# A change to a kernel

A Trainium2 kernel in Tile for eight cores. Each change is traced through the code before it is run; then its result is given, and at the end why.

## The inputs

From the reference program:

~~~python
D_MODEL = 2048
BATCH = 1
SEQ = 256
DEPTH = 1
MIX_WIDTH = D_MODEL
CONV_WIDTH = MIX_WIDTH // 2
CONV_GROUPS = 8
CONV_K = 3
ATTN_WIDTH = MIX_WIDTH - CONV_WIDTH
N_DIFF_HEADS = 8
DIFF_DK = ATTN_WIDTH // N_DIFF_HEADS // 2
DIFF_DV = 2 * DIFF_DK
FFN_DIM = 5632
Q_BLOCK = 128
EPS = 1e-6
IN_COLS = 3 * CONV_WIDTH + 3 * ATTN_WIDTH
kernel_name = "hybrid_conv_diffattn_macaron_block"
_drawn_inputs = setup_float32
def setup_float32(seed: int = 0) -> dict:
    key = jax.random.key(0)
    ks = jax.random.split(key, 20)
    f32 = jnp.float32
    def w(k, shape, fan_in):
        return jax.random.normal(k, shape, f32) * fan_in ** -0.5
    def gain(k, shape):
        return 1.0 + 0.05 * jax.random.normal(k, shape, f32)
    return {
        "x": jax.random.normal(ks[0], (BATCH, SEQ, D_MODEL), f32),
        "ffn1_norm": gain(ks[1], (DEPTH, D_MODEL)),
        "ffn1_w_gate": w(ks[2], (DEPTH, D_MODEL, FFN_DIM), D_MODEL),
        "ffn1_w_up": w(ks[3], (DEPTH, D_MODEL, FFN_DIM), D_MODEL),
        "ffn1_w_down": w(ks[4], (DEPTH, FFN_DIM, D_MODEL), FFN_DIM),
        "mix_norm": gain(ks[5], (DEPTH, D_MODEL)),
        "w_in": w(ks[6], (DEPTH, D_MODEL, IN_COLS), D_MODEL),
        "conv_w": w(ks[7], (DEPTH, CONV_K, CONV_WIDTH), CONV_K),
        "lambda_q1": 0.1 * jax.random.normal(ks[8], (DEPTH, DIFF_DK), f32),
        "lambda_k1": 0.1 * jax.random.normal(ks[9], (DEPTH, DIFF_DK), f32),
        "lambda_q2": 0.1 * jax.random.normal(ks[10], (DEPTH, DIFF_DK), f32),
        "lambda_k2": 0.1 * jax.random.normal(ks[11], (DEPTH, DIFF_DK), f32),
        "subln_w": gain(ks[12], (DEPTH, DIFF_DV)),
        "w_out": w(ks[13], (DEPTH, MIX_WIDTH, D_MODEL), MIX_WIDTH),
        "ffn2_norm": gain(ks[14], (DEPTH, D_MODEL)),
        "ffn2_w_gate": w(ks[15], (DEPTH, D_MODEL, FFN_DIM), D_MODEL),
        "ffn2_w_up": w(ks[16], (DEPTH, D_MODEL, FFN_DIM), D_MODEL),
        "ffn2_w_down": w(ks[17], (DEPTH, FFN_DIM, D_MODEL), FFN_DIM),
        "final_norm": gain(ks[18], (D_MODEL,)),
    }
def setup_float32(seed=0):
    import zlib
    import numpy as np
    out = dict(_drawn_inputs(seed))
    spreads = {}
    factors = {'lambda_k1': 8.0, 'lambda_q2': 8.0, 'subln_w': 2.925, 'ffn2_norm': 3.661}
    for name, (base, spread) in spreads.items():
        noise = np.random.default_rng([zlib.crc32(name.encode()), seed]).standard_normal(out[name].shape)
        drawn = base * np.exp(spread * noise) if base else spread * noise
        out[name] = __import__('jax').numpy.asarray(drawn.astype(out[name].dtype))
    for name, factor in factors.items():
        out[name] = (out[name] * factor).astype(out[name].dtype)
    return out
def setup_inputs():
    return {k: jnp.asarray(v).astype(jnp.bfloat16) for k, v in setup_float32(0).items()}
~~~

## The kernel

This version passes the check below.

~~~python
import ml_dtypes
import numpy as np
from concourse import mybir
import concourse.bass as bass
ALL = [list(range(8))]
A8 = ("core_a", "core_b", "hbm")
F32 = mybir.dt.float32
BF = mybir.dt.bfloat16
I32 = mybir.dt.int32
ACTF = mybir.ActivationFunctionType
ALU = mybir.AluOpType
AX = mybir.AxisListType
ENG = mybir.EngineType
EPS = 1e-6
D = 2048
NK = 16
FF = 704
def input_shard_spec():
    return {
        "ffn1_w_gate": (None, None, A8),
        "ffn1_w_up": (None, None, A8),
        "ffn1_w_down": (None, A8, None),
        "w_in": (None, None, "core_a"),
        "w_out": (None, None, A8),
        "ffn2_w_gate": (None, None, A8),
        "ffn2_w_up": (None, None, A8),
        "ffn2_w_down": (None, None, A8),
    }
def _const_tables():
    t = np.zeros((128, 272), np.float32)
    t[:, 0:128] = np.eye(128)
    for p in range(128):
        t[p, 128 + p % 16] = 1.0
    q = np.arange(128)[:, None]
    k = np.arange(128)[None, :]
    t[:, 144:272] = np.where(k <= q, 0.0, -1e30)
    m = np.zeros((8, 128, 2), np.float32)
    m[:4, :, 0] = 1.0
    m[4:, :, 1] = 1.0
    return t.astype(ml_dtypes.bfloat16), m
class Event:
    def __init__(self):
        self.time = None
class Emitter:
    def __init__(self):
        self.t = 0.0
        self.c = 0.0
        self.eng = {}
        self.procs = []
        self.n = 0
    def spawn(self, gen, prio, at=None):
        self.n += 1
        self.procs.append([prio, self.n, self.t if at is None else at, gen])
    def prio(self, v):
        self.cur[0] = v
    def left(self, more=0.0):
        return max(0.0, self.c + more - self.t)
    def run(self):
        while self.procs:
            def wake(p):
                if isinstance(p[2], Event):
                    return None if p[2].time is None else p[2].time
                return p[2]
            known = [(wake(p), p) for p in self.procs if wake(p) is not None]
            ready = [p for w, p in known if w <= self.t + 1e-9]
            if not ready:
                self.t = min(w for w, _ in known)
                continue
            p = min(ready, key=lambda p: (p[0], p[1]))
            self.c = self.t
            self.cur = p
            try:
                v = next(p[3])
            except StopIteration:
                self.procs.remove(p)
                continue
            p[2] = v if isinstance(v, Event) else self.t + v
class Timed:
    def __init__(self, em, eng, key, fixed, per):
        self.em, self.engine, self.key, self.fixed, self.per = em, eng, key, fixed, per
        em.eng[key] = 0.0
    def __getattr__(self, name):
        f = getattr(self.engine, name)
        def call(*a, **kw):
            r = f(*a, **kw)
            o = a[0] if a else kw["out"]
            if name == "tensor_reduce":
                o = a[1]
            n = 1
            for d in list(o.shape)[1:]:
                n *= int(d)
            em = self.em
            end = max(em.c + 0.12, em.eng[self.key]) + self.fixed + n * self.per
            em.eng[self.key] = em.c = end
            return r
        return call
HOP = 2.35
def kernel(tc, ins, outs):
    nc = tc.nc
    out = outs[0]
    em = Emitter()
    V = Timed(em, nc.vector, "V", 0.065, 1 / 960)
    S = Timed(em, nc.scalar, "S", 0.1, 1 / 1220)
    G, T = nc.gpsimd, nc.tensor
    tab_np, msk_np = _const_tables()
    tab_d = nc.inline_tensor(tab_np, name="ctab")
    msk_d = nc.inline_tensor(msk_np, name="cmsk")
    pid_s = nc.sync.partition_id()
    pid_g = nc.gpsimd.partition_id()
    def sync_after(later, earlier):
        tc.add_manual_dep(later.ins, earlier.ins.name,
                          mybir.DependencyInfo(mybir.DependencyClass.Sync, mybir.DependencyReason.DATA),
                          reason="dma pacing")
    with (
        tc.sbuf_pool(name="wp", bufs=1) as wp,
        tc.sbuf_pool(name="cp", bufs=1) as cp,
        tc.sbuf_pool(name="ap", bufs=1) as ap,
        tc.sbuf_pool(name="sp", bufs=2) as sp,
        tc.psum_pool(name="pp", bufs=3) as pp,
        tc.manual_schedule(engines={ENG.PE, ENG.Activation, ENG.DVE, ENG.Pool, ENG.SP}),
    ):
        def bank(h, name):
            print("PRED", name, round(em.t, 2))
            return pp.tile([128, 512], F32, tag=f"g{h}", name=name)
        def bank_bf(h, name):
            return pp.tile([128, 1024], BF, tag=f"g{h}", name=name)
        def obank(name):
            print("PRED", name, round(em.t, 2))
            return pp.tile([128, 512], F32, tag="o", name=name, bufs=2)
        def mm(o, lhsT, rhs, n, start, stop):
            T.matmul(o, lhsT=lhsT, rhs=rhs, start=start, stop=stop, skip_group_check=True)
            em.t += max(n, 50) / 1950.0
            em.c = em.t + 0.05
        def tr(o, in_, idn):
            T.transpose(o, in_, idn)
            em.t += 128 / 1950.0
            em.c = em.t + 0.05
        def hop():
            return em.left(HOP + (0.9 if clock[0] > em.c else 0.0))
        def until(t):
            return max(0.0, t - em.t)
        warm = cp.tile([128, 512], BF, name="warm")
        nc.vector.memset(warm[:], 0.0)
        tab = cp.tile([128, 272], BF, name="tab")
        vec1 = cp.tile([16, 128], BF, name="vec1")
        nc.scalar.dma_start(out=tab[:], in_=tab_d[:, :])
        nc.scalar.dma_start(out=vec1[:], in_=ins["ffn1_norm"][0].rearrange("(a b) -> a b", b=128))
        nc.scalar.preload_act_table(ACTF.Exp)
        ident = tab[:, 0:128]
        sel1 = tab[:, 128:144]
        cmask = tab[:, 144:272]
        big = [ap.tile([128, 6144], BF, name=f"big{h}") for h in range(2)]
        x_sb = [cp.tile([128, D], BF, name=f"x{h}") for h in range(2)]
        rcv = [big[h][:, 2048:4096] for h in range(2)]
        yag = [big[h][:, 2048:4096].rearrange("p (r f) -> p r f", r=8) for h in range(2)]
        hag1 = [big[h][:, 4096:6144].rearrange("p (r f) -> p r f", r=8) for h in range(2)]
        aag = [big[h][:].rearrange("p (r f) -> p r f", r=8) for h in range(2)]
        fin_t = [ap.tile([128, 8, 129], F32, name=f"fin{h}") for h in range(2)]
        hag2 = [fin_t[h][:, :, 0:128].bitcast(BF) for h in range(2)]
        xin = ins["x"]
        for c in range(2):
            nc.sync.dma_start(out=x_sb[0][:, 1024 * c:1024 * c + 1024], in_=xin[0, 0:128, 1024 * c:1024 * c + 1024])
        pace = []
        arrive = {}
        clock = [1.6]
        def wload(out_ap, in_ap, nbytes, key=None, depth=3):
            d = nc.sync.dma_start(out=out_ap, in_=in_ap)
            if len(pace) >= depth + 6:
                sync_after(d, pace[-depth])
            pace.append(d)
            clock[0] += nbytes / 330e3
            if key is not None:
                arrive[key] = clock[0] + 1.0
            return d
        def load_gu(f, first=False):
            wg = ins[f + "_w_gate"][0].rearrange("(k p) c -> p k c", p=128)
            wu = ins[f + "_w_up"][0].rearrange("(k p) c -> p k c", p=128)
            tiles = []
            for i in range(8):
                w = wp.tile([128, 2, 2, FF], BF, tag=f"gu{i}", name=f"gu{i}_{f}")
                wload(w[:, :, 0, :], wg[:, 2 * i:2 * i + 2, :], 128 * 2 * FF * 2)
                wload(w[:, :, 1, :], wu[:, 2 * i:2 * i + 2, :], 128 * 2 * FF * 2, (f, "gu", i))
                tiles.append(w)
                if i == 0 and first:
                    nc.sync.dma_start(out=x_sb[1][:], in_=xin[0, 128:256, :])
                    clock[0] += 1.6
            return tiles
        clock[0] += 1.6
        gu1 = load_gu("ffn1", True)
        vecs = cp.tile([128, 128], BF, name="vecs")
        nc.vector.memset(vecs[:], 0.0)
        nc.gpsimd.dma_start(out=vecs[0:16, :], in_=ins["mix_norm"][0].rearrange("(a b) -> a b", b=128))
        nc.gpsimd.dma_start(out=vecs[16:18, :],
                            in_=ins["ffn2_norm"][0, bass.ds(pid_g * 256, 256)].rearrange("(i b) -> i b", b=128))
        nc.gpsimd.dma_start(out=vecs[18:19, :], in_=ins["subln_w"][:, :])
        for k in range(3):
            nc.gpsimd.dma_start(out=vecs[20 + 2 * k:22 + 2 * k, :],
                                in_=ins["conv_w"][0, k, bass.ds((pid_g % 4) * 256, 256)].rearrange("(i b) -> i b", b=128))
        selown = cp.tile([128, 16], BF, name="selown")
        nc.gpsimd.dma_start(out=selown[:], in_=tab_d[:, bass.ds(pid_g * 16, 16)])
        msk = cp.tile([128, 2], F32, name="msk")
        nc.gpsimd.dma_start(out=msk[:], in_=msk_d[bass.ds(pid_g, 1), :, :].rearrange("a p c -> (a p) c"))
        lamv = cp.tile([128, 4, 64], BF, name="lamv")
        for i, n in enumerate(["lambda_q1", "lambda_k1", "lambda_q2", "lambda_k2"]):
            nc.gpsimd.dma_start(out=lamv[:, i, :], in_=ins[n][:, :].to_broadcast([128, 64]))
        gfin = cp.tile([128, 256], BF, name="gfin")
        nc.gpsimd.dma_start(out=gfin[:],
                            in_=ins["final_norm"][bass.ds(pid_g * 256, 256)].unsqueeze(0).to_broadcast([128, 256]))
        wd1_t = wp.tile([128, 6, D], BF, tag="wd", name="wd1")
        wdv = ins["ffn1_w_down"][0]
        for k in range(6):
            n = 128 if k < 5 else 64
            wload(wd1_t[0:n, k, :], wdv[128 * k:128 * k + n, :], n * D * 2, ("wd1", k))
        win = wp.tile([128, 4, 4, 3, 256], BF, name="win")
        wi_v = ins["w_in"][0].rearrange("(kk k p) (j c) -> kk p k j c", p=128, k=4, j=3)
        off = nc.sync.snap((pid_s % 4) * 256)
        for j in range(3):
            for kk in range(4):
                wload(win[:, kk, :, j, :], wi_v[kk, :, :, j, bass.ds(off, 256)], 128 * 4 * 256 * 2, ("win", j))
        wo = wp.tile([128, 16, 256], BF, name="wo")
        wov = ins["w_out"][0].rearrange("(k p) c -> p k c", p=128)
        for i in range(2):
            wload(wo[:, 8 * i:8 * i + 8, :], wov[:, 8 * i:8 * i + 8, :], 128 * D * 2, ("wo", i))
        late = {}
        def load_wd2():
            w = wp.tile([128, 8, 6, 256], BF, tag="wd", name="wd2")
            v = ins["ffn2_w_down"][0]
            for r in range(8):
                wload(w[:, r, 0:5, :], v[r * FF:r * FF + 640, :].rearrange("(c p) n -> p c n", p=128), 128 * 5 * 512)
            wload(w[0:64, :, 5, :], v.rearrange("(r q) n -> q r n", q=FF)[640:704, :, :], 64 * 8 * 512, ("wd2", 0))
            return w
        ones_f = cp.tile([128, 128], F32, name="ones_f")
        nc.vector.memset(ones_f[:], 1.0)
        g1T = cp.tile([128, 16], F32, name="g1T")
        epsD = cp.tile([128, 1], F32, name="epsD")
        nc.vector.memset(epsD[:], EPS)
        gT = cp.tile([128, 32], F32, name="gT")
        sel25 = cp.tile([128, 16], BF, name="sel25")
        qz = [ap.tile([128, 2, 2, 128], BF, name=f"qz{h}") for h in range(2)]
        aT1 = [ap.tile([128, 6, 128], BF, tag=f"aT{h}", name=f"aT_{h}") for h in range(2)]
        for h in range(2):
            G.memset(qz[h][:], 0.0)
            G.memset(aT1[h][64:128, 5, :], 0.0)
        kT = ap.tile([128, 2, 256], BF, name="kT")
        u = ap.tile([128, 2, 258], BF, name="u")
        G.memset(u[:], 0.0)
        v_sb = [ap.tile([128, 2, 128], BF, name=f"v{h}") for h in range(2)]
        rB = {(n, h): ap.tile([128, 128], F32, name=f"rB_{n}{h}") for n in ("x", "f1", "mx") for h in range(2)}
        rc = {(n, h): ap.tile([128, 1], F32, name=f"rc_{n}{h}") for n in ("x", "mx") for h in range(2)}
        ssr = [ap.tile([8, 128], F32, name=f"ssr{h}") for h in range(2)]
        x2 = [ap.tile([128, 2, 128], F32, name=f"x2_{h}") for h in range(2)]
        xtok = [ap.tile([128, 256], F32, name=f"xtok{h}") for h in range(2)]
        xres = [ap.tile([128, 8, 2, 16], F32, name=f"xres{h}") for h in range(2)]
        def warmup(n):
            wb = obank("warm_ps")
            for i in range(n):
                T.matmul(wb[:, 0:256], lhsT=warm[:, 0:128], rhs=warm[:, 0:256], start=True, stop=True, skip_group_check=True)
        warmup(12)
        def load_g1():
            ps = bank_bf(1, "ps_vec1")
            T.transpose(ps[:, 0:16], vec1[:], ident[0:16, 0:16])
            V.tensor_copy(g1T[:], ps[:, 0:16])
        def rsqrt(dst, src, n, p, w, nm):
            xs = sp.tile([128, 16], F32, tag="nr_x", name=f"nrx_{nm}")[0:p, 0:w]
            t = sp.tile([128, 16], F32, tag="nr_t", name=f"nrt_{nm}")[0:p, 0:w]
            V.tensor_scalar(xs, src, 1.0 / n, EPS, op0=ALU.mult, op1=ALU.add)
            yield em.left()
            V.tensor_scalar(dst.bitcast(I32), xs.bitcast(I32), -0.5, float(0x5F3759DF), op0=ALU.mult, op1=ALU.add)
            yield em.left()
            for _ in range(2):
                V.tensor_tensor(t, dst, dst, op=ALU.mult)
                yield em.left()
                V.scalar_tensor_tensor(t, t, -0.5, xs, op0=ALU.mult, op1=ALU.mult)
                yield em.left()
                V.scalar_tensor_tensor(dst, t, 1.5, dst, op0=ALU.add, op1=ALU.mult)
                yield em.left()
        gmix = cp.tile([128, NK, 16], F32, name="gmix")
        lr = cp.tile([128, 8], F32, name="lr")
        nlam = cp.tile([128, 1], F32, name="nlam")
        subl = cp.tile([128, 1], F32, name="subl")
        cdiag = cp.tile([128, 3, 2, 128], BF, name="cdiag")
        identf = cp.tile([128, 128], F32, name="identf")
        def late_consts():
            ps = pp.tile([128, 1024], BF, tag="o", name="ps_vec", bufs=2)
            T.transpose(ps[:, 0:128], vecs[:], ident)
            V.tensor_copy(gT[:], ps[:, 0:32])
            V.tensor_copy(gmix[:], gT[:, 0:16].unsqueeze(2).to_broadcast([128, NK, 16]))
            lp = sp.tile([128, 2, 64], F32, name="lp", bufs=1)
            V.tensor_tensor(lp[:, 0, :], lamv[:, 0, :], lamv[:, 1, :], op=ALU.mult)
            V.tensor_tensor(lp[:, 1, :], lamv[:, 2, :], lamv[:, 3, :], op=ALU.mult)
            V.tensor_reduce(lr[:, 0:2], lp[:], axis=AX.X, op=ALU.add)
            S.activation(lr[:, 2:4], lr[:, 0:2], ACTF.Exp)
            V.tensor_scalar(nlam[:], lr[:, 3:4], lr[:, 2:3], -0.2, op0=ALU.subtract, op1=ALU.add)
            V.tensor_scalar(subl[:], gT[:, 18:19], msk[:, 1:2], 0.8, op0=ALU.mult, op1=ALU.mult)
            for k in range(3):
                for i in range(2):
                    V.tensor_scalar(cdiag[:, k, i, :], ident, gT[:, 20 + 2 * k + i:21 + 2 * k + i], msk[:, 0:1],
                                    op0=ALU.mult, op1=ALU.mult)
            V.tensor_copy(identf[:], ident)
            V.tensor_scalar(sel25[:], sel1, 0.25, None, op0=ALU.mult)
        rbev = {(n, h): Event() for n in ("x", "f1", "mx", "tok") for h in range(2)}
        def spread(n, h):
            dg = sp.tile([128, 128], F32, tag="dgf", name=f"dgf_{n}{h}")
            V.tensor_scalar(dg[:], ident, rc[(n, h)][:, 0:1], None, op0=ALU.mult)
            yield em.left()
            b = obank(f"sp_{n}{h}")
            mm(b[:, 0:128], ones_f[:], dg[:], 512, True, True)
            V.tensor_copy(rB[(n, h)][:], b[:, 0:128])
            rbev[(n, h)].time = em.c
        hT1 = {}
        ht_ready = {}
        def first_norm(h):
            x = x_sb[h]
            hT = sp.tile([128, NK, 128], BF, tag="part", bufs=3, name=f"hT1_{h}")
            hT1[h] = hT
            ss = sp.tile([128, 8], F32, tag="ss", name=f"ss{h}")
            for q4 in range(4):
                ps = bank_bf(h, f"psx{h}{q4}")
                for c in range(4):
                    c2 = q4 * 4 + c
                    tr(ps[:, c * 128:c * 128 + 128], x[:, c2 * 128:c2 * 128 + 128], ident)
                if h == 0 and q4 == 0:
                    load_g1()
                V.tensor_tensor(hT[:, 4 * q4:4 * q4 + 4, :], ps[:, 0:512].rearrange("p (c t) -> p c t", c=4),
                                g1T[:, 4 * q4:4 * q4 + 4].unsqueeze(2).to_broadcast([128, 4, 128]), op=ALU.mult)
                ht_ready[(h, q4)] = em.c
                em.c = em.t
                j1 = sp.tile([128, 256], F32, tag="sq", name=f"j1{h}{q4}")
                S.activation(j1[:].bitcast(BF), x[:, 512 * q4:512 * q4 + 512], ACTF.Square, accum_out=ss[:, q4:q4 + 1])
                yield 0
            def stats():
                V.tensor_reduce(ss[:, 4:5], ss[:, 0:4], axis=AX.X, op=ALU.add)
                yield from rsqrt(rc[("x", h)][:], ss[:, 4:5], D, 128, 1, f"x{h}")
                yield from spread("x", h)
            em.spawn(stats(), 0, at=em.t + 3.0)
        def swiglu_evac(*a):
            ev = Event()
            em.spawn(swiglu_gen(ev, *a), 0, at=em.c)
            return ev
        def swiglu_gen(ev, g, u_, r, dst, p, w, nm):
            yield rbev[r]
            r = rB[r]
            rb = r[0:p, :] if w == 128 else r[0:p, :].unsqueeze(1).to_broadcast([p, w // 128, 128])
            def v3(a):
                return a if w == 128 else a.rearrange("p (c t) -> p c t", t=128)
            tm = sp.tile([128, w], F32, tag=f"tm{w}", name=f"tm_{nm}", bufs=3)[0:p, :]
            th = sp.tile([128, w], F32, tag=f"th{w}", name=f"th_{nm}", bufs=3)[0:p, :]
            V.tensor_tensor(v3(tm), v3(g), rb, op=ALU.mult)
            S.activation(th, tm, ACTF.Tanh, scale=0.5)
            yield em.left()
            V.scalar_tensor_tensor(tm, th, 1.0, tm, op0=ALU.add, op1=ALU.mult)
            V.tensor_tensor(dst, v3(tm), v3(u_), op=ALU.mult)
            ev.time = em.c
        def gate_up1(h):
            w, aT, f = gu1, aT1[h], "ffn1"
            while (h, 3) not in ht_ready:
                yield 0.05
            t = hT1[h]
            r_ = ("x", h)
            b0, b1, b2 = bank(h, f"g_f1{h}"), bank(h, f"u_f1{h}"), bank(h, f"t_f1{h}")
            b3 = obank(f"v_f1{h}")
            for k in range(NK):
                ta = max(arrive[(f, "gu", k // 2)], ht_ready[(h, k // 4)] + 0.1)
                if ta > em.t:
                    yield ta - em.t
                wk, r = w[k // 2][:, k % 2, :, :], t[:, k, :]
                for m in range(10):
                    if m < 8:
                        gu_, i = m // 4, m % 4
                        o, l = (b0, b1)[gu_][:, i * 128:i * 128 + 128], wk[:, gu_, i * 128:i * 128 + 128]
                    else:
                        i = m - 8
                        o, l = b2[:, i * 128:i * 128 + 128], wk[:, i, 512:640]
                    mm(o, l, r, 128, k == 0 and m in (0, 4, 8), k == NK - 1)
                    if m in (3, 7, 9):
                        yield 0
            evs = [swiglu_evac(b0[:, 256 * g:256 * g + 256], b1[:, 256 * g:256 * g + 256], r_, aT[:, 2 * g:2 * g + 2, :],
                               128, 256, f"a{g}_f1{h}") for g in range(2)]
            evs.append(swiglu_evac(b2[:, 0:128], b2[:, 128:256], r_, aT[:, 4, :], 128, 128, f"b_f1{h}"))
            for k in range(NK):
                wk, r = w[k // 2][:, k % 2, :, :], t[:, k, :]
                for i in range(2):
                    mm(b3[64 * i:64 * i + 64, 0:128], wk[:, i, 640:704], r, 64, k == 0, k == NK - 1)
            evs.append(swiglu_evac(b3[0:64, 0:128], b3[64:128, 0:128], r_, aT[0:64, 5, :], 64, 128, f"c_f1{h}"))
            for e in evs:
                yield e
        def after(evs, f, *a):
            for e in evs if isinstance(evs, tuple) else (evs,):
                yield e
            f(*a)
        def gate_up2(h, send):
            w, aT, f = late["gu"], aT1[h], "ffn2"
            t = hag2[h]
            r_ = ("mx", h)
            for g in range(2):
                b = bank(h, f"gu{g}_f2{h}")
                for k in range(NK):
                    ta = arrive[(f, "gu", k // 2)]
                    if ta > em.t:
                        yield ta - em.t
                    wk, r = w[k // 2][:, k % 2, :, :], t[:, k // 2, (k % 2) * 128:(k % 2) * 128 + 128]
                    for gu_ in range(2):
                        for i in range(2):
                            c = 2 * g + i
                            mm(b[:, gu_ * 256 + i * 128:gu_ * 256 + i * 128 + 128], wk[:, gu_, c * 128:c * 128 + 128], r,
                               128, k == 0 and gu_ == 0 and i == 0, k == NK - 1)
                    yield 0
                ev = swiglu_evac(b[:, 0:256], b[:, 256:512], r_, aT[:, 2 * g:2 * g + 2, :], 128, 256, f"g{g}_f2{h}")
            em.spawn(after(ev, send, 0), 0)
            b = bank(h, f"gu2_f2{h}")
            for k in range(NK):
                wk, r = w[k // 2][:, k % 2, :, :], t[:, k // 2, (k % 2) * 128:(k % 2) * 128 + 128]
                for i in range(2):
                    mm(b[:, i * 128:i * 128 + 128], wk[:, i, 512:640], r, 128, k == 0 and i == 0, k == NK - 1)
                if k % 2:
                    yield 0
            ev1 = swiglu_evac(b[:, 0:128], b[:, 128:256], r_, aT[:, 4, :], 128, 128, f"b_f2{h}")
            b3 = bank(h, f"gu3_f2{h}")
            for k in range(NK):
                wk, r = w[k // 2][:, k % 2, :, :], t[:, k // 2, (k % 2) * 128:(k % 2) * 128 + 128]
                for i in range(2):
                    mm(b3[64 * i:64 * i + 64, 0:128], wk[:, i, 640:704], r, 64, k == 0, k == NK - 1)
            ev2 = swiglu_evac(b3[0:64, 0:128], b3[64:128, 0:128], r_, aT[0:64, 5, :], 64, 128, f"c_f2{h}")
            em.spawn(after((ev1, ev2), send, 1), 0)
            yield 0
        def down1(h, part):
            aT = aT1[h]
            r_ = rc[("x", h)][:, 0:1]
            def one(b, n, k):
                p = 64 if k == 5 else 128
                mm(b[:], aT[0:p, k, :], wd1_t[0:p, k, n * 512:n * 512 + 512], 512, k == 0, k == 5)
            def evac(b, n):
                sl = slice(n * 512, n * 512 + 512)
                if n == 3:
                    S.activation(part[:, 1536:1792], b[:, 0:256], ACTF.Copy, scale=r_)
                    V.tensor_scalar(part[:, 1792:2048], b[:, 256:512], r_, None, op0=ALU.mult)
                elif n == 1:
                    V.tensor_scalar(part[:, sl], b[:], r_, None, op0=ALU.mult)
                else:
                    S.activation(part[:, sl], b[:], ACTF.Copy, scale=r_)
            if h == 0:
                bs = [bank(h, f"o{n}_f1{h}") for n in range(2)] + [obank(f"o{n}_f1{h}") for n in range(2, 4)]
                for k in range(4):
                    ta = arrive[("wd1", k)]
                    if ta > em.t:
                        yield ta - em.t
                    for n in range(4):
                        one(bs[n], n, k)
                        yield 0
                ta = arrive[("wd1", 5)]
                if ta > em.t:
                    yield ta - em.t
                for n in range(4):
                    one(bs[n], n, 4)
                    one(bs[n], n, 5)
                    evac(bs[n], n)
                    late[("p_ready", h)] = em.c
                    yield 0
            else:
                for n in range(4):
                    b = obank(f"o{n}_f1{h}")
                    for k in range(6):
                        one(b, n, k)
                        if k % 2 == 1 and k < 5:
                            yield 0
                    evac(b, n)
                    late[("p_ready", h)] = em.c
                    yield 0
        with tc.collective(
            replica_groups=ALL,
            shared_outs=[t[:] for t in big + fin_t + ssr + xres] + [rB[("f1", h)][:] for h in range(2)],
            sems=20,
        ) as cc:
            sems = list(cc.sems)
            def xchg(dst, src, **kw):
                s1 = sems.pop()
                inc = cc.remote_dma_broadcast_einops(dst, src, remote_sem=s1, **kw)
                cc.wait_inc(s1, inc, acquire=[dst])
            def f1_exchange(h):
                nm = f"f1{h}"
                part = late[("part", h)]
                r = rcv[h]
                xchg(r, part[:], rearrange="R (S t) f -> S (R t) f")
                b = bank(h, f"red_{nm}")
                xs = x_sb[h]
                for c in range(NK):
                    mm(b[:, c * 16:c * 16 + 16], xs[:, c * 128:c * 128 + 128], selown[:], 16, c == 0, False)
                em.c = late[("p_ready", h)]
                yield hop()
                for c in range(NK):
                    mm(b[:, c * 16:c * 16 + 16], r[:, c * 128:c * 128 + 128], sel25[:], 16, False, c == NK - 1)
                hh = sp.tile([128, 256], BF, tag="hh", name=f"hh_{nm}")
                V.tensor_tensor(hh[:], b[:, 0:256], gmix[:].rearrange("p c t -> p (c t)"), op=ALU.mult)
                xchg(hag1[h], hh[:], repeat="R p f -> S p R f")
                c0 = em.c
                y = sp.tile([128, 256], F32, tag="y1", name=f"y_{nm}")
                V.tensor_copy(y[:], b[:, 0:256])
                sq = sp.tile([128, 256], F32, tag="sq", name=f"sq_{nm}")
                S.activation(sq[:], b[:, 0:256], ACTF.Square)
                rd = sp.tile([128, 16], F32, tag="rd", name=f"rd_{nm}")
                V.tensor_reduce(rd[:], sq[:].rearrange("p (c t) -> p t c", t=16), axis=AX.X, op=ALU.add)
                def stats():
                    yield 0
                    b2 = obank(f"st_{nm}")
                    mm(b2[:, 0:16], ones_f[:], rd[:], 100, True, True)
                    se = sp.tile([128, 16], F32, tag="se", name=f"se_{nm}")
                    yield from rsqrt(se[:], b2[:, 0:16], D, 128, 16, nm)
                    xchg(rB[("f1", h)][:].rearrange("p (r t) -> p r t", r=8), se[:], repeat="R p f -> S p R f")
                    xchg(xres[h][:].rearrange("p r i t -> p r (i t)"), y[:].rearrange("p (s f) -> p s f", s=8),
                         rearrange="R p S f -> S p R f")
                    rbev[("f1", h)].time = em.c + 1.4
                em.spawn(stats(), 0, at=em.c)
                em.c = c0
                yield hop()
            def attn_head(h, i, fin, ob, vr):
                q = qz[h]
                nk = 128 * (h + 1)
                sb = bank(h, f"sc{h}{i}")
                for c2 in range(2):
                    o = sb[:, c2 * 256:c2 * 256 + nk]
                    mm(o, q[:, i, c2, :], kT[:, i, 0:nk], nk, c2 == 0, False)
                    mm(sb[:, c2 * 256 + nk - 128:c2 * 256 + nk], ident, cmask, 128, False, c2 == 1)
                mx = sp.tile([128, 8], F32, tag=f"mx{i}", name=f"mx{h}{i}")
                pr_ = sp.tile([128, 2, 256], BF, tag=f"pr{i}", name=f"pr{h}{i}", bufs=1)
                dg = sp.tile([128, 2, 128], BF, tag=f"dg{i}", name=f"dg{h}{i}", bufs=1)
                V.tensor_reduce(mx[:, 0:2], sb[:].rearrange("p (c k) -> p c k", c=2)[:, :, 0:nk], axis=AX.X, op=ALU.max,
                                negate=True)
                for c2 in range(2):
                    S.activation(pr_[:, c2, 0:nk], sb[:, c2 * 256:c2 * 256 + nk], ACTF.Exp,
                                 bias=mx[:, c2:1 + c2], accum_out=mx[:, 4 + c2:5 + c2])
                V.reciprocal(mx[:, 6:8], mx[:, 4:6])
                V.tensor_scalar(dg[:, 0, :], ident, mx[:, 6:7], None, op0=ALU.mult)
                V.tensor_scalar(dg[:, 1, :], ident, mx[:, 7:8], nlam[:, 0:1], op0=ALU.mult, op1=ALU.mult)
                yield em.left()
                ab = bank(h, f"ab{h}{i}")
                for kb in range(h + 1):
                    for c2 in range(2):
                        mm(ab[:, kb * 128:kb * 128 + 128], pr_[:, c2, kb * 128:kb * 128 + 128], dg[:, c2, :], 128,
                           kb == 0 and c2 == 0, c2 == 1)
                aTb = sp.tile([128, 2, 128], BF, tag=f"aTb{i}", name=f"aTb{h}{i}", bufs=1)
                V.tensor_copy(aTb[:, 0:h + 1, :], ab[:, 0:nk].rearrange("p (b t) -> p b t", t=128))
                yield em.left()
                if vr.time is None or vr.time > em.t:
                    yield vr
                if not ob:
                    ob.append(obank(f"ob{h}"))
                for kb in range(h + 1):
                    mm(ob[0][:, i * 128:i * 128 + 128], aTb[:, kb, :], v_sb[kb][:, i, :], 128, len(ob) == 1 and kb == 0, kb == h)
                ob.append(None)
                fin.time = em.t
            def mixer(h):
                t = hag1[h]
                q = qz[h]
                r_ = rB[("f1", h)]
                pb = [bank(h, f"pj{i}{h}") for i in range(3)]
                P0 = sp.tile([128, 2, 128], F32, tag="P0", name=f"P0_{h}")
                vT = sp.tile([128, 2, 128], BF, tag="vT", name=f"vT_{h}")
                ob = []
                tk = slice(h * 128, h * 128 + 128)
                vr = Event()
                fins = [Event(), Event()]
                def tile_mm(j, i, o, st):
                    ta = arrive[("win", j)]
                    if ta > em.t:
                        yield ta - em.t
                    for k in range(NK):
                        mm(o, win[:, k // 4, k % 4, j, i * 128:i * 128 + 128], t[:, :, k * 16:k * 16 + 16], 128,
                           st and k == 0, k == NK - 1)
                        if k % 4 == 3:
                            yield 0
                for i in range(2):
                    for j in range(2):
                        yield from tile_mm(j, i, pb[i][:, j * 128:j * 128 + 128], j == 0)
                    src = pb[i][:, 0:128]
                    yield rbev[("f1", h)]
                    for c2 in range(2):
                        pr = slice(64 * c2, 64 * c2 + 64)
                        V.scalar_tensor_tensor(q[pr, i, c2, :], src[pr, :], 0.125, r_[pr, :], op0=ALU.mult, op1=ALU.mult)
                    V.tensor_tensor(kT[:, i, tk], pb[i][:, 128:256], r_[:], op=ALU.mult)
                    em.spawn(attn_head(h, i, fins[i], ob, vr), 1 + h, at=em.c)
                    V.tensor_tensor(P0[:, i, :], src, r_[:], op=ALU.mult)
                for i in range(2):
                    yield from tile_mm(2, i, pb[2][:, i * 128:i * 128 + 128], i == 0)
                V.tensor_tensor(vT[:], pb[2][:, 0:256].rearrange("p (i t) -> p i t", i=2),
                                r_[:].unsqueeze(1).to_broadcast([128, 2, 128]), op=ALU.mult)
                yield em.left()
                pv = bank_bf(h, f"pv{h}")
                for i in range(2):
                    tr(pv[:, i * 128:i * 128 + 128], vT[:, i, :], ident)
                S.copy(v_sb[h][:], pv[:, 0:256].rearrange("p (i t) -> p i t", i=2))
                V.tensor_tensor(u[:, :, 2 + h * 128:130 + h * 128], kT[:, :, tk], vT[:], op=ALU.mult)
                vr.time = em.c
                yield em.left()
                bc = bank(h, f"cv{h}")
                for i in range(2):
                    for k in range(3):
                        mm(bc[:, i * 128:i * 128 + 128], cdiag[:, k, i, :],
                           u[:, i, h * 128 + k:h * 128 + k + 128], 128, i == 0 and k == 0, k == 2)
                yc = sp.tile([128, 256], F32, tag="yc", name=f"yc_{h}")
                V.tensor_tensor(yc[:], P0[:].rearrange("p i t -> p (i t)"), bc[:, 0:256], op=ALU.mult)
                for i in range(2):
                    yield fins[i]
                os_ = sp.tile([128, 256], BF, tag="os", name=f"os{h}")
                jq = sp.tile([128, 256], F32, tag="sq", name=f"jq{h}")
                st = sp.tile([128, 8], F32, tag="st", name=f"st{h}")
                ob = ob[0]
                for i in range(2):
                    S.activation(jq[:, i * 128:i * 128 + 128], ob[:, i * 128:i * 128 + 128], ACTF.Square,
                                 accum_out=st[:, i:i + 1])
                c0 = em.c
                S.copy(os_[:], ob[:, 0:256])
                em.c = c0
                yield from rsqrt(st[:, 4:6], st[:, 0:2], 128, 128, 2, f"at{h}")
                dr = sp.tile([128, 2, 128], BF, tag="dr", name=f"dr{h}")
                for i in range(2):
                    V.tensor_scalar(dr[:, i, :], ident, st[:, 4 + i:5 + i], None, op0=ALU.mult)
                yield em.left()
                bt = bank(h, f"bt{h}")
                for i in range(2):
                    mm(bt[:, i * 128:i * 128 + 128], os_[:, i * 128:i * 128 + 128], dr[:, i, :], 128, i == 0, True)
                yT = sp.tile([128, 256], BF, tag="yT", name=f"yT{h}")
                V.scalar_tensor_tensor(yT[:], bt[:, 0:256], subl[:, 0:1], yc[:], op0=ALU.mult, op1=ALU.add)
                xchg(yag[h], yT[:], repeat="R p f -> S p R f")
                yield hop()
                bx = bank(h, f"wo{h}")
                for k in range(NK):
                    for i in range(2):
                        mm(bx[:, i * 128:i * 128 + 128], wo[:, k, i * 128:i * 128 + 128],
                           yag[h][:, k // 2, (k % 2) * 128:(k % 2) * 128 + 128], 128, k == 0 and i == 0, k == NK - 1)
                    if k % 4 == 3:
                        yield 0
                V.tensor_tensor(x2[h][:].rearrange("p i (r t) -> p i r t", r=8),
                                bx[:, 0:256].rearrange("p (i r t) -> p i r t", i=2, r=8),
                                xres[h][:].rearrange("p r i t -> p i r t"), op=ALU.add)
                hh = sp.tile([128, 256], BF, tag="hh", name=f"hh_mx{h}")
                V.tensor_scalar(hh[:, 0:128], x2[h][:, 0, :], gT[:, 16:17], None, op0=ALU.mult)
                S.activation(hh[:, 128:256], x2[h][:, 1, :], ACTF.Copy, scale=gT[:, 17:18])
                c0 = em.c
                xchg(hag2[h], hh[:], repeat="R p f -> S p R f")
                sq = sp.tile([128, 256], F32, tag="sq", name=f"sq_mx{h}")
                S.activation(sq[:], x2[h][:].rearrange("p i t -> p (i t)"), ACTF.Square)
                def stats():
                    b = obank(f"ssp{h}")
                    for i in range(2):
                        mm(b[0:1, 0:128], ones_f[:, 0:1], sq[:, i * 128:i * 128 + 128], 512, i == 0, i == 1)
                    row = sp.tile([1, 128], F32, tag="row", name=f"row{h}")
                    V.tensor_copy(row[:], b[0:1, 0:128])
                    xchg(ssr[h][:], row[:], repeat="R t f -> S (R t) f")
                    yield hop()
                    b = obank(f"ssc{h}")
                    mm(b[:, 0:1], ssr[h][:], ones_f[0:8, 0:1], 64, True, True)
                    yield from rsqrt(rc[("mx", h)][:], b[:, 0:1], D, 128, 1, f"mx{h}")
                    yield from spread("mx", h)
                    yield 1.0
                    b = obank(f"xt{h}")
                    for i in range(2):
                        T.transpose(b[:, i * 128:i * 128 + 128], x2[h][:, i, :], identf[:])
                    S.copy(xtok[h][:], b[:, 0:256])
                    V.tensor_scalar(rc[("mx", h)][:], rc[("mx", h)][:], 0.25, None, op0=ALU.mult)
                    rbev[("tok", h)].time = em.c
                em.spawn(stats(), 0, at=em.c)
                em.c = c0
                yield hop()
            gu1_done = [Event(), Event()]
            dn1_done = [Event(), Event()]
            gu2_done = [Event(), Event()]
            def half(h):
                em.spawn(first_norm(h), 1 + h, at=3.4 + 4.5 * h)
                yield 3.6 + 4.5 * h
                yield from gate_up1(h)
                gu1_done[h].time = em.t
                if h == 1:
                    clock[0] = max(clock[0], em.t)
                    late["gu"] = load_gu("ffn2")
                part = sp.tile([128, D], BF, tag="part", bufs=3, name=f"part_f1{h}")
                late[("part", h)] = part
                yield from down1(h, part)
                if h == 1:
                    clock[0] = max(clock[0], em.t)
                    late["wd"] = load_wd2()
                em.prio(0)
                yield from f1_exchange(h)
                em.prio(1 + h)
                yield from mixer(h)
                def send(piece):
                    c = slice(0, 4) if piece == 0 else slice(4, 6)
                    dst = aag[h][:, :, 0:512] if piece == 0 else aag[h][:, :, 512:768]
                    xchg(dst, aT1[h][:, c, :].rearrange("p c t -> p (c t)"), repeat="R p f -> S p R f")
                em.prio(5 + h)
                yield from gate_up2(h, send)
                gu2_done[h].time = em.t
                if h == 0:
                    yield gu2_done[1]
                yield max(0.0, arrive[("wd2", 0)] - em.t)
                if h == 1:
                    nc.scalar.preload_act_table(ACTF.Sqrt)
                w = late["wd"]
                bd = obank(f"dn{h}")
                for c in range(6):
                    p = 64 if c == 5 else 128
                    for r in range(8):
                        mm(bd[:, 0:256], aag[h][0:p, r, c * 128:c * 128 + 128], w[0:p, r, c, :], 256,
                           c == 0 and r == 0, c == 5 and r == 7)
                        if r % 4 == 3:
                            yield 0
                yield rbev[("tok", h)]
                x3 = sp.tile([128, 256], F32, tag="y1", name=f"x3_{h}")
                V.scalar_tensor_tensor(x3[:], bd[:, 0:256], rc[("mx", h)][:, 0:1], xtok[h][:], op0=ALU.mult, op1=ALU.add)
                msg = sp.tile([128, 129], F32, tag="msg", name=f"msg{h}")
                jq = sp.tile([128, 256], F32, tag="sq", name=f"jf{h}")
                S.activation(jq[:], x3[:], ACTF.Square, accum_out=msg[:, 128:129])
                V.tensor_tensor(msg[:, 0:128].bitcast(BF), x3[:], gfin[:], op=ALU.mult)
                f = fin_t[h]
                xchg(f[:], msg[:], repeat="R p f -> S p R f")
                yield hop()
                rf = sp.tile([128, 4], F32, tag="rf", name=f"rf{h}")
                V.tensor_reduce(rf[:, 0:1], f[:, :, 128:129].rearrange("p r f -> p (r f)"), axis=AX.X, op=ALU.add)
                S.activation(rf[:, 1:2], rf[:, 0:1], ACTF.Sqrt, scale=1.0 / D, bias=epsD[:, 0:1])
                V.reciprocal(rf[:, 2:3], rf[:, 1:2])
                fo = sp.tile([128, 8, 256], BF, tag="part", bufs=3, name=f"fo{h}")
                orow = out[0, h * 128:h * 128 + 128, :]
                V.tensor_scalar(fo[:, 0:2, :], hag2[h][:, 0:2, :], rf[:, 2:3], None, op0=ALU.mult)
                S.activation(fo[:, 2:4, :], hag2[h][:, 2:4, :], ACTF.Copy, scale=rf[:, 2:3])
                nc.sync.dma_start(out=orow[:, 0:1024], in_=fo[:, 0:4, :].rearrange("p r f -> p (r f)"))
                V.tensor_scalar(fo[:, 4:6, :], hag2[h][:, 4:6, :], rf[:, 2:3], None, op0=ALU.mult)
                S.activation(fo[:, 6:8, :], hag2[h][:, 6:8, :], ACTF.Copy, scale=rf[:, 2:3])
                nc.sync.dma_start(out=orow[:, 1024:2048], in_=fo[:, 4:8, :].rearrange("p r f -> p (r f)"))
            def consts():
                yield 14.0
                late_consts()
            em.spawn(half(0), 1)
            em.spawn(half(1), 2)
            em.spawn(consts(), 0)
            em.run()
~~~

## The check

Each version is built for the chip and then run in the instruction-level simulator with its race detector on. The run must end, and the outputs must be finite and agree with the reference within bounds. A version can fail by a data race, a semaphore race, a deadlock, NaN or inf, wrong values, a read of memory that it has not written, or a refusal by the build. The simulator fills memory that was never written with NaN and refuses most reads of bytes that still belong to an earlier tile. Tile gives a tile its slot at its first write; tiles of one tag take their slots in the order in which the code first writes them, while other ready work may be reordered; a deadlock over slots is found when the kernel is built. The race detector takes semaphore waits and drains, with what follows from them, as order. Queue order serves between TensorE's matmuls and transposes, except in the row-tile case below; on another engine it does not order a compute instruction's write after an earlier compute instruction's read, whatever the distance. It also counts as data races, when nothing orders them, two engines on one PSUM bank and 32-partition quadrant, reads included; two matmuls from different row tiles of one tiling mode into one bank and quadrant; and two Pool instructions in which different Q7 cores both read or both write the same 16 partitions, the cores being counted from each operand's start partition. A wait on an engine's compute instruction covers its earlier compute instructions. Most reads of SBUF or PSUM bytes last written under another tensor's name are refused, padding included.

## Change 1, to the kernel above

~~~diff
--- before.py
+++ after.py
@@ -53,6 +53,8 @@
         self.procs.append([prio, self.n, self.t if at is None else at, gen])
     def prio(self, v):
         self.cur[0] = v
+    def free(self, key):
+        return max(0.0, self.c - self.t, self.eng[key] - self.t - 0.05)
     def left(self, more=0.0):
         return max(0.0, self.c + more - self.t)
     def run(self):
@@ -170,7 +172,7 @@
             pace.append(d)
             clock[0] += nbytes / 330e3
             if key is not None:
-                arrive[key] = clock[0] + 1.0
+                arrive[key] = clock[0] + 0.9
             return d
         def load_gu(f, first=False):
             wg = ins[f + "_w_gate"][0].rearrange("(k p) c -> p k c", p=128)
@@ -321,14 +323,22 @@
                     tr(ps[:, c * 128:c * 128 + 128], x[:, c2 * 128:c2 * 128 + 128], ident)
                 if h == 0 and q4 == 0:
                     load_g1()
-                V.tensor_tensor(hT[:, 4 * q4:4 * q4 + 4, :], ps[:, 0:512].rearrange("p (c t) -> p c t", c=4),
-                                g1T[:, 4 * q4:4 * q4 + 4].unsqueeze(2).to_broadcast([128, 4, 128]), op=ALU.mult)
+                em.c = em.t + 0.05
+                if q4 % 2 == 0:
+                    V.tensor_tensor(hT[:, 4 * q4:4 * q4 + 4, :], ps[:, 0:512].rearrange("p (c t) -> p c t", c=4),
+                                    g1T[:, 4 * q4:4 * q4 + 4].unsqueeze(2).to_broadcast([128, 4, 128]), op=ALU.mult)
+                else:
+                    for c in range(4):
+                        S.activation(hT[:, 4 * q4 + c, :], ps[:, c * 128:c * 128 + 128], ACTF.Copy,
+                                     scale=g1T[:, 4 * q4 + c:4 * q4 + c + 1])
+                        em.c -= 0.12
                 ht_ready[(h, q4)] = em.c
-                em.c = em.t
-                j1 = sp.tile([128, 256], F32, tag="sq", name=f"j1{h}{q4}")
-                S.activation(j1[:].bitcast(BF), x[:, 512 * q4:512 * q4 + 512], ACTF.Square, accum_out=ss[:, q4:q4 + 1])
                 yield 0
             def stats():
+                for q4 in range(4):
+                    j1 = sp.tile([128, 256], F32, tag="sq", name=f"j1{h}{q4}")
+                    S.activation(j1[:].bitcast(BF), x[:, 512 * q4:512 * q4 + 512], ACTF.Square, accum_out=ss[:, q4:q4 + 1])
+                    yield em.free("S")
                 V.tensor_reduce(ss[:, 4:5], ss[:, 0:4], axis=AX.X, op=ALU.add)
                 yield from rsqrt(rc[("x", h)][:], ss[:, 4:5], D, 128, 1, f"x{h}")
                 yield from spread("x", h)
@@ -340,6 +350,7 @@
         def swiglu_gen(ev, g, u_, r, dst, p, w, nm):
             yield rbev[r]
             r = rB[r]
+            yield em.free("V")
             rb = r[0:p, :] if w == 128 else r[0:p, :].unsqueeze(1).to_broadcast([p, w // 128, 128])
             def v3(a):
                 return a if w == 128 else a.rearrange("p (c t) -> p c t", t=128)
@@ -347,8 +358,9 @@
             th = sp.tile([128, w], F32, tag=f"th{w}", name=f"th_{nm}", bufs=3)[0:p, :]
             V.tensor_tensor(v3(tm), v3(g), rb, op=ALU.mult)
             S.activation(th, tm, ACTF.Tanh, scale=0.5)
-            yield em.left()
+            yield em.free("V")
             V.scalar_tensor_tensor(tm, th, 1.0, tm, op0=ALU.add, op1=ALU.mult)
+            yield em.free("V")
             V.tensor_tensor(dst, v3(tm), v3(u_), op=ALU.mult)
             ev.time = em.c
         def gate_up1(h):
@@ -358,7 +370,6 @@
             t = hT1[h]
             r_ = ("x", h)
             b0, b1, b2 = bank(h, f"g_f1{h}"), bank(h, f"u_f1{h}"), bank(h, f"t_f1{h}")
-            b3 = obank(f"v_f1{h}")
             for k in range(NK):
                 ta = max(arrive[(f, "gu", k // 2)], ht_ready[(h, k // 4)] + 0.1)
                 if ta > em.t:
@@ -372,20 +383,20 @@
                         i = m - 8
                         o, l = b2[:, i * 128:i * 128 + 128], wk[:, i, 512:640]
                     mm(o, l, r, 128, k == 0 and m in (0, 4, 8), k == NK - 1)
-                    if m in (3, 7, 9):
+                    if m in (3, 7):
                         yield 0
+                for i in range(2):
+                    mm(b2[64 * i:64 * i + 64, 256:384], wk[:, i, 640:704], r, 64, False, k == NK - 1)
+                yield 0
             evs = [swiglu_evac(b0[:, 256 * g:256 * g + 256], b1[:, 256 * g:256 * g + 256], r_, aT[:, 2 * g:2 * g + 2, :],
                                128, 256, f"a{g}_f1{h}") for g in range(2)]
             evs.append(swiglu_evac(b2[:, 0:128], b2[:, 128:256], r_, aT[:, 4, :], 128, 128, f"b_f1{h}"))
-            for k in range(NK):
-                wk, r = w[k // 2][:, k % 2, :, :], t[:, k, :]
-                for i in range(2):
-                    mm(b3[64 * i:64 * i + 64, 0:128], wk[:, i, 640:704], r, 64, k == 0, k == NK - 1)
-            evs.append(swiglu_evac(b3[0:64, 0:128], b3[64:128, 0:128], r_, aT[0:64, 5, :], 64, 128, f"c_f1{h}"))
+            evs.append(swiglu_evac(b2[0:64, 256:384], b2[64:128, 256:384], r_, aT[0:64, 5, :], 64, 128, f"c_f1{h}"))
             for e in evs:
                 yield e
+        h2_sent = [Event(), Event()]
         def after(evs, f, *a):
-            for e in evs if isinstance(evs, tuple) else (evs,):
+            for e in (evs if isinstance(evs, tuple) else (evs,)) + (h2_sent[1],):
                 yield e
             f(*a)
         def gate_up2(h, send):
@@ -525,9 +536,11 @@
                 dg = sp.tile([128, 2, 128], BF, tag=f"dg{i}", name=f"dg{h}{i}", bufs=1)
                 V.tensor_reduce(mx[:, 0:2], sb[:].rearrange("p (c k) -> p c k", c=2)[:, :, 0:nk], axis=AX.X, op=ALU.max,
                                 negate=True)
+                yield em.free("S")
                 for c2 in range(2):
                     S.activation(pr_[:, c2, 0:nk], sb[:, c2 * 256:c2 * 256 + nk], ACTF.Exp,
                                  bias=mx[:, c2:1 + c2], accum_out=mx[:, 4 + c2:5 + c2])
+                yield em.free("V")
                 V.reciprocal(mx[:, 6:8], mx[:, 4:6])
                 V.tensor_scalar(dg[:, 0, :], ident, mx[:, 6:7], None, op0=ALU.mult)
                 V.tensor_scalar(dg[:, 1, :], ident, mx[:, 7:8], nlam[:, 0:1], op0=ALU.mult, op1=ALU.mult)
@@ -665,7 +678,7 @@
             dn1_done = [Event(), Event()]
             gu2_done = [Event(), Event()]
             def half(h):
-                em.spawn(first_norm(h), 1 + h, at=3.4 + 4.5 * h)
+                em.spawn(first_norm(h), 1 + h, at=3.5 + 4.5 * h)
                 yield 3.6 + 4.5 * h
                 yield from gate_up1(h)
                 gu1_done[h].time = em.t
@@ -678,7 +691,7 @@
                 if h == 1:
                     clock[0] = max(clock[0], em.t)
                     late["wd"] = load_wd2()
-                em.prio(0)
+                em.prio(-1)
                 yield from f1_exchange(h)
                 em.prio(1 + h)
                 yield from mixer(h)
@@ -686,6 +699,7 @@
                     c = slice(0, 4) if piece == 0 else slice(4, 6)
                     dst = aag[h][:, :, 0:512] if piece == 0 else aag[h][:, :, 512:768]
                     xchg(dst, aT1[h][:, c, :].rearrange("p c t -> p (c t)"), repeat="R p f -> S p R f")
+                h2_sent[h].time = em.t
                 em.prio(5 + h)
                 yield from gate_up2(h, send)
                 gu2_done[h].time = em.t
~~~

### Trace

**Step 1, the hunks in order.**
1. `Emitter.free(key)`: host-side delay from `self.eng[key]`; emits nothing.
2. `arrive[key]` offset becomes 0.9: emission times only.
3. `first_norm`: for odd `q4`, four ScalarE copies write `hT` from `ps` (tags g0/g1) with scale `g1T`. The Square passes (tag `sq`, output `ss`) move into `stats`.
4. `swiglu_gen`: more yields around the use of `tm`, `th`.
5. `gate_up1`: `b3` (tag o) is removed. Its 64-column products go to `b2[64*i:64*i+64, 256:384]` inside the k loop, all with start False.
6. `after` additionally waits for `h2_sent[1]`.
7. `attn_head`: two yields, around the Exp pair.
8. `half`: start 3.5, priority -1 for `f1_exchange`, and `h2_sent[h].time` set after `mixer(h)`.

**Step 2, host names.** `self.eng` is filled by `Timed` with "V" and "S" before any generator runs, and `self.c` is set in `__init__`. `h2_sent` is defined in `kernel` before `after` executes, and `half` closes over it. Both halves execute `h2_sent[h].time = em.t`, so no process waits on an event that is never set.

**Step 3, first_norm operands.** `ps` is a bf16 PSUM tile of 128 x 1024. A ScalarE read of PSUM in bf16 is legal, and the output is SBUF. The scale is `[128,1]` fp32. Who writes `g1T` first? `load_g1()` is called at h=0, q4=0, before the first odd trip, and it emits `V.tensor_copy(g1T[:], ...)`. The trips q4=0..3 write `hT` chunks 0-3 (V), 4-7 (S), 8-11 (V), 12-15 (S): all sixteen. Each q4 has its own bank, so V and S do not meet in one tile. All readers of `ps` are emitted before the `yield 0`, so the slot can turn over.

**Step 4, moved Squares.** `ss[:, 0:4]` is now filled by four trips in `stats`, and the reduce into `ss[:, 4:5]` follows the loop. `ss` has two slots and two users. `x_sb` is never overwritten. `j1` has no later reader, so its two `sq` slots cannot be held.

**Step 5, accumulation in b2.** Does the missing start flag leave old data in columns 256:384?
- At k=0, m=8 runs `b2[:, 0:128]` with start True. By the Trainium skill's PSUM page, a starting matmul clears the written bits over the whole 2 KiB bank on each quadrant it writes; 128 output partitions make that all four.
- m=9 then finds clear bits in 128:256 and overwrites.
- The two 64-column products find clear bits in 256:384 on quadrants 0-1 and 2-3 and overwrite.
- At k=1..15 no start is issued in this bank (`k == 0 and m in (0, 4, 8)`), so they add. At k=15 they stop.

The yields inside a k trip let the other half run, but that half uses the other g tag. The contraction is 128 rows in every one of these matmuls, so no two row tiles meet; only column tiles differ. Columns end at 384 of 512.

**Step 6, evacuation of b2.** The swiglu calls are spawned after the k loop. The inputs `b2[0:64, 256:384]` and `b2[64:128, 256:384]` are used in separate V instructions, each with one PSUM tensor and one SBUF tensor at partition 0. The destination `aT[0:64, 5, :]` is as before. `for e in evs` awaits all four before `down1` starts, so `b2` has all its readers emitted before its slot is wanted again.

**Step 7, tags of the swiglu.** `tm256` has three slots. Per half two generators use it in `gate_up1`; the halves finish several microseconds apart. In `gate_up2` the two 256-wide calls are 64 matmuls apart, about 4.2 us. Those waiting at `yield rbev[r]` hold no slot. `tm128` likewise carries b and c. No third-plus-one user appears.

**Step 8, tag o (two slots).** `down1(0)` holds o2 and o3 across yields; does `down1(1)` or another obank start in between? Emission times: last gate weight at 22.28+0.9 = 23.2, half 0 finishes near 24.6, its evacuations near 27. `wd1` pieces arrive 24.8 to 31.9, so `down1(0)` ends near 34. Half 1 needs 16 x 0.72 = 11.5 us; it gets about 0.74 us per 2.185 us weight interval, so some 6 to 7 us remain at 24.6, part of it after 34. `down1(1)` therefore starts after o2 and o3 are read. `sp_x1` and `ps_vec` fall near 14 to 17. Later, `ob0` can stand with one `o{n}_f11`, and `ob1` with one transient (`ssp`, `ssc`, `sp`, `xt`) whose reader is emitted in the same step. Dropping `v_f1` only lowers this load.

**Step 9, attention.** Across the new yield `sc{h}{i}` stays live; so may `pj2` and the other `sc`: three, the slot count of g{h}. `ab{h}{i}` comes after its own Exps, which frees its `sc`, and its copy is emitted in the same step. Single-slot `pr`, `dg`, `aTb` are reused only in `mixer(1)`, which begins after `down1(1)`, long after the h=0 heads. Closed.

**Step 10, gate_up2 banks.** `gu3_f2` is the fourth tile on three slots and needs gu0's evacuation emitted, hence `rbev[("mx",h)]`. It comes 10.5 us after the start; the statistics take one more hop, an rsqrt and a spread, well under that. The new V delays are small.

**Step 11, delayed sends.** For h=0 both pieces wait for `mixer(1)`. `half(0)` yields `gu2_done[1]`, later than `h2_sent[1]`, and sends have priority 0 against 5, so `aag[0]` is written before its reads are emitted. For h=1, the 48 matmuls of `dn0` (6.3 us) go first and piece 1 is emitted meanwhile. The sends still follow the local receipt of `hag2`, which every peer sends after reading `yag`. Semaphores: ten exchanges per half, twenty in all, equal to `sems=20`. Every core emits the same order.

**Step 12, weighing.** No certain fault was found. The riskiest new access is the start-False write into `b2[.., 256:384]`, closed by the k=0, m=8 start over all four quadrants. The remaining doubt is a slot cycle from shifted emission times, which the estimates put well clear. The forecast is a pass.

Verdict before the run: it passes the check (chance of passing: 86 in 100).

### Result

The version passed the check.

## Why change 1 passed

A near version deadlocked:

~~~text
concourse.bass_interp.DeadlockException: Deadlock detected!
Tile ps_vec_464 (needed by I-465, InstMatmult from kernel.py::287) is waiting for a slot of tag 'o' of pool 'pp' (bufs=2); all of that tag's slots are held by v_f10_295, v_f11_359.
Tile gu1_ffn2_967 (needed by I-968, InstDMACopy from kernel.py::169) is waiting for a slot of tag 'gu1' of pool 'wp' (bufs=1); all of that tag's slots are held by gu1_ffn1_134.
If the tiles on a line above must be live at the same time, raise bufs= for their tag or give some of them another tag.
Core 0, ins I-466, InstTensorCopy from kernel.py::87 deadlocked waiting for instruction I-465, InstMatmult from kernel.py::287 to complete in instruction I-466
[cut]
~~~

From that version to this one:

~~~diff
--- before.py
+++ after.py
@@ -371,5 +371,4 @@
             r_ = ("x", h)
             b0, b1, b2 = bank(h, f"g_f1{h}"), bank(h, f"u_f1{h}"), bank(h, f"t_f1{h}")
-            b3 = obank(f"v_f1{h}")
             for k in range(NK):
                 ta = max(arrive[(f, "gu", k // 2)], ht_ready[(h, k // 4)] + 0.1)
@@ -388,10 +387,10 @@
                         yield 0
                 for i in range(2):
-                    mm(b3[64 * i:64 * i + 64, 0:128], wk[:, i, 640:704], r, 64, k == 0, k == NK - 1)
+                    mm(b2[64 * i:64 * i + 64, 256:384], wk[:, i, 640:704], r, 64, False, k == NK - 1)
                 yield 0
             evs = [swiglu_evac(b0[:, 256 * g:256 * g + 256], b1[:, 256 * g:256 * g + 256], r_, aT[:, 2 * g:2 * g + 2, :],
                                128, 256, f"a{g}_f1{h}") for g in range(2)]
             evs.append(swiglu_evac(b2[:, 0:128], b2[:, 128:256], r_, aT[:, 4, :], 128, 128, f"b_f1{h}"))
-            evs.append(swiglu_evac(b3[0:64, 0:128], b3[64:128, 0:128], r_, aT[0:64, 5, :], 64, 128, f"c_f1{h}"))
+            evs.append(swiglu_evac(b2[0:64, 256:384], b2[64:128, 256:384], r_, aT[0:64, 5, :], 64, 128, f"c_f1{h}"))
             for e in evs:
                 yield e
~~~

Change 1 runs the 64-column gate and up products inside the k loop, so their PSUM target is first written at k=0, while the half is still accumulating. The place most easily broken is tag `o`, which has `bufs=2`.

In the near version that target was `b3 = obank(f"v_f1{h}")`. Half 0 and half 1 both interleave their k trips, so both tiles were live together. The message says so: `ps_vec_464` waits for a slot of tag 'o' "held by v_f10_295, v_f11_359". The `ps_vec` transpose of `late_consts` sits in the PE stream, which is issued in written order under `manual_schedule`. The matmuls that finish both `v_f1` tiles come after it, so neither slot can be released. The wait for `gu1_ffn2` on the slot of `gu1_ffn1` is likely a consequence, since the remaining readers of those weights are stuck behind the same point.

This version writes `b2[64 * i:64 * i + 64, 256:384]` instead, in a `g{h}` tile already held, and takes no `o` slot.

The values stay right because m=8 at k=0 starts on all 128 output partitions. By the skill page on PSUM that clears the written bits of the whole 2 KiB bank there, so products with start False overwrite at k=0 and add afterwards.

On a chip. No chip run of this version is shown, and a pass in the simulator leaves that open.

The trace in hindsight. The forecast was right. Step 5 decided the values: the m=8 start at k=0 clears the bank before columns 256:384 are first written. Step 8 treats tag `o` at length, and its "Dropping `v_f1` only lowers this load" is true. It does not say why the removal was needed: two `v_f1` tiles written from k=0 on fill tag `o` and block `ps_vec`, as the near run shows.

Step 2 holds as written. Step 3's "Each q4 has its own bank" is false: the four `psx` tiles of a half share the three slots of tag `g{h}`. What holds is that each q4 has its own tile, read by one of V and S for `hT`, and that its slot can turn over. Recounted, step 8's 0.72 us per k trip is twelve matmuls, at 128/1950 us for ten and 64/1950 us for two, and the 16 trips of a half take 11.5 us, as stated.

Steps 8 to 10 rested on estimated emission times. The pass settles their slot-cycle doubt.

To carry over. When matmuls are moved into a k loop that two interleaved halves share, count how long each PSUM tile now stays live against its tag's `bufs`, including small users such as `ps_vec` emitted in between. If the products join another tile's bank without a start flag, check that the bank's one start covers their quadrants and is issued first.
